# A change to a kernel

A Trainium2 kernel in raw Bass for eight cores. Each change is traced through the code before it is run; then its result is given, and at the end why.

## The inputs

From the reference program:

~~~python
D_MODEL = 1024
BATCH = 1
SEQ = 512
DEPTH = 1
CHUNK = 64
EPS = 1e-6
NEG_INF = -1e30
SSD_EXPAND = 2
D_SSD = SSD_EXPAND * D_MODEL
SSD_HEAD_DIM = 64
SSD_HEADS = D_SSD // SSD_HEAD_DIM
SSD_GROUPS = 4
SSD_STATE = 128
CONV_K = 4
CONV_DIM = D_SSD + 2 * SSD_GROUPS * SSD_STATE
ATTN_HEAD_DIM = 64
ATTN_HEADS = D_MODEL // ATTN_HEAD_DIM
ATTN_KV_HEADS = 4
ROPE_DIM = ATTN_HEAD_DIM // 4
ROPE_THETA = 500000.0
IDX_HEADS = 8
IDX_DIM = 64
DSA_MAX_TOPK = 256
QBLOCK = 128
IN_SIZES = (D_SSD, CONV_DIM, SSD_HEADS,
            ATTN_HEADS * ATTN_HEAD_DIM, ATTN_KV_HEADS * ATTN_HEAD_DIM, ATTN_KV_HEADS * ATTN_HEAD_DIM,
            IDX_HEADS * IDX_DIM, IDX_DIM, IDX_HEADS,
            D_MODEL, D_MODEL)
IN_DIM = sum(IN_SIZES)
PEER_HEADS = 8
PEER_TOPK = 16
N_KEYS = 128
N_EXPERTS = N_KEYS * N_KEYS
PEER_DKEY = 128
PEER_BLOCK = 128
kernel_name = "hybrid_ssd_dsa_peer_adaln_block"
~~~

The reference program's inputs, by name, type and shape, before any split over the cores:

~~~text
x: float32 [1, 512, 1024]
c: float32 [1, 1024]
positions: int32 [1, 512]
w_ada: float32 [1, 1024, 6144]
b_ada: float32 [1, 6144]
g_norm1: float32 [1, 1024]
g_norm2: float32 [1, 1024]
w_in: float32 [1, 1024, 9320]
conv_w: float32 [1, 4, 3072]
conv_b: float32 [1, 3072]
dt_bias: float32 [1, 32]
a_log: float32 [1, 32]
d_skip: float32 [1, 32]
g_ssd: float32 [1, 2048]
q_norm_g: float32 [1, 64]
k_norm_g: float32 [1, 64]
w_ssd_br: float32 [1, 2048, 1024]
w_attn_br: float32 [1, 1024, 1024]
w_out: float32 [1, 1024, 1024]
w_peer_q: float32 [1, 1024, 1024]
peer_subkeys: float32 [1, 8, 2, 128, 64]
peer_u: float32 [1, 16384, 1024]
peer_v: float32 [1, 16384, 1024]
~~~

## The kernel

This version passes the check below. Parts that the changes do not touch are left out, as marked.

~~~python
from contextlib import ExitStack
from itertools import islice
import numpy as np
import concourse.bass as bass
from concourse import mybir
P = 128
CORES = 8
T, D = 512, 1024
OWN = T // CORES
OWN0 = T - OWN
NT, NK = T // P, D // P
EPS = 1e-6
BIG = 1e30
SSD_H, SSD_P, SSD_G, SSD_N = 32, 64, 4, 128
D_SSD = SSD_H * SSD_P
NY = D_SSD // P
GH = SSD_H // SSD_G
NX = (D_SSD + 2 * SSD_G * SSD_N) // P
CONV_K = 4
AH, KVH, DH = 16, 4, 64
HH = AH // 2
IH = 8
TOPK = 128
ROT = 8
ROPE_THETA = 500000.0
PH, PK, NKEYS = 8, 16, 128
QH = PH // 2
C_Z, C_XS, C_B, C_C, C_DT = 0, 2048, 4096, 4608, 5120
C_Q, C_K, C_QI, C_KI, C_WI, C_G = 5152, 6176, 6688, 7200, 7264, 7272
NSMALL = SSD_H + DH + IH
CW = 512
UW = 1024
RING = 8
AC = 512
THIRD = 2 * D
SLOTS = QH * PK
TWO_PI = 2 * np.pi
# ... lines 38 to 40 left out
MAGIC = 12582912.0
PI_F = 3.1415925
OWN_PRODUCTS = ("z0", "z1", "gs", "ga")
ROW_TILES = (3, 8, 12)
ROWS_IN = (2, 2, 2, 1, 1, 3, 2, 3, 2, 3, 3, 3, 3, 0, 0, 0)
ROWS_TO = [2 + sum(ROWS_IN[:t]) for t in range(NY + 1)]
ROW_BLOCKS = (("U", 0), ("U", 1), ("V", 0), ("U", 2), ("V", 1), ("U", 3), ("V", 2), ("V", 3))
GATHERS = [(n, PK * j + i) for n, j in ROW_BLOCKS for i in range(PK)]
GATHER_AT = {g: i for i, g in enumerate(GATHERS)}
FIRST_ROUNDS = 6
ATTN0 = 6
TP_BANK = (2, 3, 4, 5, 6, 4, 5, 6, 7)
OUT_UNITS = [(n, j) for n in range(2) for j in (0, 2, 1, 3)]
def unit_names():
    u = []
    for k in range(NK // 2):
        u += [("ada0", 4 * k + i) for i in range(4)] + [("kv", k)]
    rows = iter([("row", j) for j in range(4 * NK)])
    tiles = iter([("b", j) for j in range(4)] + [(f"xs{b}", j) for b in range(SSD_G) for j in range(4)])
    u += [("qi", j) for j in range(4)] + [next(tiles)] + [("q", j) for j in range(4)] + [next(tiles)] + [("q", j) for j in range(4, 8)]
    u += [("c", 0), ("c", 1), next(tiles), ("c", 2), ("c", 3), next(tiles), next(tiles), next(rows), next(tiles), next(rows)]
    for t in range(NY):
        own = OWN_PRODUCTS[t // 4]
        u += list(islice(tiles, 1)) + [(own, 2 * (t % 4)), (own, 2 * (t % 4) + 1)] + list(islice(rows, ROWS_IN[t]))
    u += [("br_a", j) for j in range(8)] + [("br_s", j) for j in range(16)]
    u += [("out", 4 * n + j) for n, j in OUT_UNITS] + [("pq", j) for j in range(8)]
    return u
EARLY = [("br_a", 7), ("out", OUT_UNITS[0][1])]
SIDE = EARLY + [("br_s", j) for j in range(11, 16)]
ALL_UNITS = unit_names()
KV_UNITS = [u for u in ALL_UNITS if u[0] == "kv"]
UNITS = [u for u in ALL_UNITS if u not in SIDE and u not in KV_UNITS]
UNIT_AT = {n: i for i, n in enumerate(UNITS)}
VEC_ORDER = {u: i for i, u in enumerate(u for u in UNITS if u[0] == "ada0")}
ROW_ORDER = {u: i for i, u in enumerate(u for u in UNITS if u[0] == "row")}
SPLIT = {u: i for i, u in enumerate(u for u in UNITS if u[0] == "b" or u[0].startswith("xs"))}
PE_UNITS = [u for u in ALL_UNITS if u not in SPLIT and u not in VEC_ORDER and u not in ROW_ORDER and u not in KV_UNITS]
LAST = {u[0]: u for u in PE_UNITS}
PE_ORDER = {u: i for i, u in enumerate(u for u in PE_UNITS if LAST[u[0]] != u)}
PACK = (("b_ada", 2 * NK), ("g1", NK), ("mask", T), ("conv_w", NX * CONV_K), ("conv_b", NX), ("dt_bias", SSD_H), ("a_log", SSD_H),
        ("d_skip", SSD_H), ("q_g", DH), ("k_g", DH), ("mask_t", NT), ("pos", NT + 1))
PACK_AT = [(n, sum(w for _, w in PACK[:i]), w) for i, (n, w) in enumerate(PACK)]
PACK_W = sum(w for _, w in PACK)
PACK_1 = 3 * NK + T
class Steps:
    def __init__(self, eng, sem):
        self.eng, self.sem, self.n = eng, sem, 0
    def __call__(self, ins):
        ins.then_inc(self.sem, 1)
        self.n += 1
        return ins
    def wait(self, behind=0):
        if self.n > behind:
            self.eng.wait_ge(self.sem, self.n - behind)
def build(nc, A):
    F, R, U32, I32 = mybir.dt.float32, mybir.dt.float32r, mybir.dt.uint32, mybir.dt.int32
    ALU, ACT, AX = mybir.AluOpType, mybir.ActivationFunctionType, mybir.AxisListType
    BASE = 16512
    KB = 1024
    def at(name, shape, kb, dt=F):
        return nc.alloc_sbuf_tensor_at(name, shape, dt, offset=BASE + int(kb * KB))
    cpos = [64 * KB]
    def const(name, shape, dt=F):
        n = 4 * int(np.prod(shape[1:]))
        t = nc.alloc_sbuf_tensor_at(name, shape, dt, offset=BASE + cpos[0])
        cpos[0] += (n + 31) // 32 * 32
        assert cpos[0] <= 85 * KB, name
        return t
    hTh, hTl = at("hTh", [P, NK, T], 0, R), at("hTl", [P, NK, T], 16, R)
    ring = at("ring", [P, RING, UW], 32)
    ident, ones, tri, after = const("ident", [P, P]), const("ones", [P, P]), const("tri", [P, P]), const("after", [P, P])
    fold = const("fold", [P, P])
    eps = const("eps", [P, 1])
    iota16 = const("iota16", [P, PK])
    mod, cT = const("mod", [P, NK, 2]), const("cT", [P, NK])
    part, a1 = const("part", [P, 2, 2]), const("a1", [P, NK])
    pack = const("pack", [P, PACK_W])
    field = {n: pack[:, o:o + w] for n, o, w in PACK_AT}
    bada, g1 = field["b_ada"].rearrange("p (k i) -> p k i", i=2), field["g1"]
    convw, convb = field["conv_w"].rearrange("p (m k) -> p m k", k=CONV_K), field["conv_b"]
    dtb, alog, dskip, qg, kg = (field[n] for n in ("dt_bias", "a_log", "d_skip", "q_g", "k_g"))
    maskt, mask, posi = field["mask_t"], field["mask"], field["pos"].bitcast(I32)
    gssd = const("gssd", [P, D_SSD // 2])
    posf = const("posf", [P, NT + 1])
    h_last = const("h_last", [P, NK, P])
    cosT, sinT = const("cosT", [P, NT + 1, ROT]), const("sinT", [P, NT + 1, ROT])
    wS, eacs = const("wS", [P, NT, SSD_H]), const("eacs", [P, SSD_H // 2])
    wi = const("wi", [P, IH // 2])
    side0 = nc.alloc_sbuf_tensor_at("side0", [P, UW], F, offset=BASE + cpos[0])
    dt, ad, w_small = const("dt", [P, NT, SSD_H]), const("ad", [P, NT, SSD_H]), const("w_small", [P, NK, NSMALL])
    sm = const("sm", [P, 96])
    xT = at("xT", [P, NK, T], 85)
    kvw = at("kvw", [P, len(KV_UNITS), UW], 182)
    acc = at("acc", [P, 2, AC // 2], 133)
    cTz = at("cTz", [P, NK, 32], 143)
    xsq = at("xsq", [P, NK, T], 101)
    rms = at("rms", [P, T], 149)
    xdec = at("xdec", [P, NT, CW], 85)
    btok = at("btok", [P, NT, SSD_G, SSD_N], 101)
    bT = at("bT", [P, SSD_G, T], 109)
    cacc, xsl = at("cacc", [P, 2, T], 93), at("xsl", [P, 2, T], 97)
    yT = at("yT", [P, NY, OWN], 125)
    rows1 = at("rows1", [P, 2, CW], 129)
    gt1, sh2 = rows1[:, 0], rows1[:, 1]
    whi = at("whi", [P, 2, UW], 117, R)
    wlo = [at("wlo0", [P, UW], 137, R), at("wlo1", [P, UW], 145, R)]
    ada = [at("ada0", [P, UW], 133), at("ada1", [P, UW], 113)]
    st = at("st", [P, CW], 141)
    mT = at("mT", [P, SSD_H, OWN], 149)
    kk = at("kk", [P, NT, KVH + 1, DH], 157)
    qq = at("qq", [P, HH + IH // 2, DH], 162)
    vt = at("vt", [P, NT, KVH * DH], 165)
    kT = at("kT", [P, 2, T], 169)
    kiT = at("kiT", [P, T], 175)
    qT = at("qT", [P, HH // 2, P], 173)
    qiT = at("qiT", [P, 2, P], 177)
    mb = at("mb", [P, T], 180)
    y = at("y", [P, D_SSD // 2], 182)
    z = at("z", [P, D_SSD // 2], 186)
    rr = at("rr", [P, SSD_H, OWN], 182)
    gs, ga = at("gs", [P, CW], 190), at("ga", [P, CW], 192)
    attn = at("attn", [P, HH * DH], 194)
    ctok = at("ctok", [P, CW], 192)
    cacC = at("cacC", [P, SSD_G, OWN], 190)
    adz = at("adz", [P, 2 * NT - 1, SSD_H], 143)
    cC = at("cC", [P, SSD_G, OWN], 206)
    cbm = at("cbm", [P, SSD_G, OWN], 192)
    hsq = at("hsq", [P, NT * KVH + HH, DH], 196)
    rot = at("rot", [P, 4, 32, ROT], 202)
    spl = at("spl", [P, 4, P], 141)
    rl = at("rl", [P, 4, T], 149)
    sco, work = at("sco", [P, T], 196), at("work", [P, T], 198)
    selm, eqm, cum = at("selm", [P, T], 200), at("eqm", [P, T], 202), at("cum", [P, T], 204)
    pm, pexp, pts = at("pm", [P, 2, T], 196), at("pexp", [P, 2, T], 200), at("pts", [P, 2, NT, P], 109)
    ytmp, ysq = at("ytmp", [P, CW], 204), at("ysq", [P, CW], 204)
    rows2 = at("rows2", [P, 4, CW], 157)
    sc2, gt2, g2, xh = (rows2[:, i] for i in range(4))
    attnT = at("attnT", [P, 4, P], 194)
    side = [at("side1", [P, UW], 175), side0] + [at(f"side{2 + i}", [P, UW], kb) for i, kb in enumerate((109, 165, 169, 196, 200))]
    mg, mgt, mgT = at("mg", [P, CW], 173), at("mgt", [P, CW], 175), at("mgT", [P, 4, P], 178)
    x1, h2h, h2T = at("x1", [P, CW], 165), at("h2h", [P, CW], 167), at("h2T", [P, 4, P], 169)
    x1sq = at("x1sq", [P, CW], 171)
    gh, gT, sh2T = at("gh", [P, CW], 180), at("gT", [P, 4, P], 190), at("sh2T", [P, 4, P], 192)
    subk = at("subk", [P, PH, NKEYS], 149)
    pq, pqT = at("pq", [P, CW], 171), at("pqT", [P, QH, P], 173)
    sc = at("sc", [P, QH, 2, NKEYS], 182)
    h2 = at("h2", [P, D], 186)
    cand, eqa = at("cand", [P, PK, PK], 190), at("eqa", [P, PK, PK], 191)
    v8, i8 = at("v8", [P, QH, 2, PK], 193), at("i8", [P, QH, 2, PK], 193.5, U32)
    if8 = at("if8", [P, QH, 2, PK], 197.5)
    sv, ci = at("sv", [P, QH, PK], 194.25), at("ci", [P, QH, PK], 194.5, U32)
    cab, cabf = at("cab", [P, 2, 8], 194.75, U32), at("cabf", [P, 2, 8], 195)
    sel, idxf = at("sel", [P, 2, 8], 195.25), at("idxf", [P, SLOTS], 195.5)
    idx = at("idx", [P, SLOTS], 196, U32)
    gsm = at("gsm", [P, QH, 4], 196.25)
    gex, dots, gel, coef = (at(n, [P, SLOTS], 196.5 + 0.25 * i) for i, n in enumerate(("gex", "dots", "gel", "coef")))
    place = at("place", [P, 8, OWN], 198)
    outh = at("outh", [P, CW], 200)
    row_kb = [4 * i for i in range(8)] + [85 + 4 * i for i in range(11)] + [32 + 4 * i for i in range(RING)]
    rows = [at(f"row{i}", [P, D], kb) for i, kb in enumerate(row_kb)]
    NB, OVER_RING = len(row_kb), len(row_kb) - RING
    ctx = ExitStack()
    with ctx:
        bank = [ctx.enter_context(nc.psum_tensor(f"bank{i}", [P, 512], F)) for i in range(8)]
        def sem(name):
            return ctx.enter_context(nc.semaphore(name))
        unit_in = [sem(f"unit_in{i}") for i in range(RING)]
        row_in = [sem(f"row_in{i}") for i in range(NB)]
        c_in, x_in, subk_in = sem("c_in"), [sem(f"x_in{i}") for i in range(NK // 2)], sem("subk_in")
        first_in, small_in = sem("first_in"), sem("small_in")
        unit_used, ada_used = sem("unit_used"), sem("ada_used")
        act_step, dve_step, pool_step = sem("act_step"), sem("dve_step"), sem("pool_step")
        consts_made, cond_done, mod_mm, mod_out = sem("consts_made"), sem("cond_done"), sem("mod_mm"), sem("mod_out")
        ada_out, x_scaled = sem("ada_out"), sem("x_scaled")
        kv_hi, kv_lo = sem("kv_hi"), sem("kv_lo")
        late_in, row_mm, row_out, row_added = sem("late_in"), sem("row_mm"), sem("row_out"), sem("row_added")
        row_scaled, h_hi = sem("row_scaled"), sem("h_hi")
        h_lo, w_hi, w_lo = sem("h_lo"), sem("w_hi"), sem("w_lo")
        sq_done, sq_pair, ssq_done, mean_done = sem("sq_done"), sem("sq_pair"), sem("ssq_done"), sem("mean_done")
        root_done, h_ready = sem("root_done"), sem("h_ready")
        kv_done, kv_out, small_done, small_out = sem("kv_done"), sem("kv_out"), sem("small_done"), sem("small_out")
        qi_done, qi_out, q_done, q_out = sem("qi_done"), sem("qi_out"), sem("q_done"), sem("q_out")
        rope_arg, rope_done, k_ready, q_ready = sem("rope_arg"), sem("rope_done"), sem("k_ready"), sem("q_ready")
        sp_dve, sp_act, ad_done = sem("sp_dve"), sem("sp_act"), sem("ad_done")
        c_done, c_first, c_conv, c_ready = sem("c_done"), sem("c_first"), sem("c_conv"), sem("c_ready")
        tile_done, tile_first, conv_done, silu_done = sem("tile_done"), sem("tile_first"), sem("conv_done"), sem("silu_done")
        suf_done, suf_exp, seg_done, seg_exp = sem("suf_done"), sem("suf_exp"), sem("seg_done"), sem("seg_exp")
        cb_done, m_done, w_done = sem("cb_done"), sem("m_done"), sem("w_done")
        tp_done, tp_out = sem("tp_done"), sem("tp_out")
        ix_done, rl_done, ixs_done, fold_done, ixm_done = sem("ix_done"), sem("rl_done"), sem("ixs_done"), sem("fold_done"), sem("ixm_done")
        xt_done, xt_out, st_done, st_out, yo_done, y_out = sem("xt_done"), sem("xt_out"), sem("st_done"), sem("st_out"), sem("yo_done"), sem("y_out")
        own_done, own_out = sem("own_done"), sem("own_out")
        s_done, negmax, exp_done, pt_done = sem("s_done"), sem("negmax"), sem("exp_done"), sem("pt_done")
        pt_out, pv_done, attn_done = sem("pt_out"), sem("pv_done"), sem("attn_done")
        yz_done, ysq_done, yn_done = sem("yz_done"), sem("ysq_done"), sem("yn_done")
        yt_done, yt_out = sem("yt_done"), sem("yt_out")
        brs_done, bra_done, mg_done, quarters_done = sem("brs_done"), sem("bra_done"), sem("mg_done"), sem("quarters_done")
        quarters_out = sem("quarters_out")
        o_done, x1_done, x1_sq, ss2_done = sem("o_done"), sem("x1_done"), sem("x1_sq"), sem("ss2_done")
        h2_done, h2f_done, h2_out = sem("h2_done"), sem("h2f_done"), sem("h2_out")
        pq_done, pq_out, pqt_done, pqt_out = sem("pq_done"), sem("pq_out"), sem("pqt_done"), sem("pqt_out")
        sc_done, sc_out = sem("sc_done"), sem("sc_out")
        idx_ready, side_in, gexp_done, dot_done = sem("idx_ready"), sem("side_in"), sem("gexp_done"), sem("dot_done")
        gelu_done, coef_done = sem("gelu_done"), sem("coef_done")
        placed, row_used, out_made, out_done = sem("placed"), sem("row_used"), sem("out_made"), sem("out_done")
        block = ctx.enter_context(nc.Block())
        N_LATE = 3
        product_done = {"qi": (qi_done, 1), "q": (q_done, 1), "c": (c_done, 1),
                        "br_s": (brs_done, 2), "br_a": (bra_done, 1), "out": (o_done, 1)}
        for b, name in enumerate(OWN_PRODUCTS):
            product_done[name] = (own_done, b + 1)
        def unit(u):
            if u in KV_UNITS:
                return kvw[:, u[1]]
            return side[SIDE.index(u)][:] if u in SIDE else ring[:, UNIT_AT[u] % RING]
        def wait_unit(eng, u):
            if u in SIDE:
                eng.wait_ge(side_in, 16 * len(SIDE))
                return
            if u in KV_UNITS:
                eng.wait_ge(x_in[u[1]], 32)
                return
            i = UNIT_AT[u]
            eng.wait_ge(unit_in[i % RING], 16 * (i // RING + 1))
        def lo_hi(t, h):
            return t[64 * h:64 * h + 64]
        @block.sync
        def _(sp):
            sp.dma_start(cT[:], A["cT"]).then_inc(c_in, 16)
            def load(i):
                if i >= RING:
                    old = UNITS[i - RING]
                    if old in VEC_ORDER:
                        sp.wait_ge(ada_used, VEC_ORDER[old] + 1)
                    elif old in ROW_ORDER:
                        sp.wait_ge(row_added, ROW_ORDER[old] + 1)
                    elif old in SPLIT:
                        sp.wait_ge(w_lo, SPLIT[old] + 1)
                    elif old in PE_ORDER:
                        sp.wait_ge(unit_used, PE_ORDER[old] + 1)
                    else:
                        sp.wait_ge(*product_done[old[0]])
                sp.dma_start(ring[:, i % RING], A["units"][i]).then_inc(unit_in[i % RING], 16)
            x3 = A["xT"].rearrange("p (k t) -> p k t", k=NK)
            for k in range(0, NK, 2):
                sp.dma_start(xT[:, k:k + 2], x3[:, k:k + 2]).then_inc(x_in[k // 2], 16)
            for i in range(2):
                load(i)
            sp.dma_start(pack[:, 0:PACK_1], A["pack"][:, 0:PACK_1]).then_inc(first_in, 16)
            def load_kv(j):
                sp.wait_ge(x_in[j], 16)
                sp.dma_start(kvw[:, j], A["kv"][j]).then_inc(x_in[j], 16)
            load_kv(0)
            early = UNIT_AT["ada0", 2 * NK - 1] + 1
            for i in range(2, early):
                load(i)
                if i % 4 == 3 and i > 4:
                    load_kv(i // 4)
                if i == 7:
                    sp.wait_ge(c_in, 16)
                    sp.dma_start(pack[:, PACK_1:], A["pack"][:, PACK_1:]).then_inc(c_in, 16)
            sp.dma_start(w_small[:], A["w_small"].rearrange("p (k c) -> p k c", k=NK)).then_inc(small_in, 16)
            for i in range(early, len(UNITS)):
                if UNITS[i] == ("z0", 0):
                    sp.wait_ge(tp_out, 5)
                    sp.dma_start(gssd[:], A["g_ssd"]).then_inc(late_in, 16)
                    sp.dma_start(rows1[:], A["rows1"].rearrange("p (r c) -> p r c", r=2)).then_inc(late_in, 16)
                    sp.dma_start(rows2[:], A["rows2"].rearrange("p (r c) -> p r c", r=4)).then_inc(late_in, 16)
                if UNITS[i] == ("xs2", 0):
                    sp.wait_ge(tp_out, 9)
                    sp.wait_ge(ix_done, 4)
                    sp.wait_ge(cb_done, 1)
                    sp.wait_ge(w_done, 1)
                    for n in range(len(EARLY)):
                        sp.dma_start(side[n][:], A["side"][n]).then_inc(side_in, 16)
                if UNITS[i] == ("br_a", 2):
                    sp.wait_ge(pv_done, HH)
                    for n in range(len(EARLY), len(SIDE)):
                        sp.dma_start(side[n][:], A["side"][n]).then_inc(side_in, 16)
                if UNITS[i] == ("pq", 0):
                    sp.wait_ge(y_out, SSD_G)
                    sp.dma_start(subk[:], A["subkeys"].rearrange("p (h n) -> p h n", n=NKEYS)).then_inc(subk_in, 16)
# ... lines 323 to 345 left out
            def low_part(u):
                m = SPLIT[u]
                pool.wait_ge(w_hi, m + 1)
                pool.tensor_tensor(wlo[m % 2][:], unit(u), whi[:, m % 2].bitcast(F), ALU.subtract).then_inc(w_lo, 1)
# ... lines 350 to 385 left out
        def _(act):
# ... lines 387 to 397 left out
            def high_part(u):
                m = SPLIT[u]
                wait_unit(act, u)
                if m >= 2:
                    act.wait_ge(tile_done, m - 1)
                elif m:
                    act.wait_ge(kv_done, NK // 2 - 1 + NT)
                else:
                    act.wait_ge(kv_done, NK // 2 - 1)
                act.activation(whi[:, m % 2], unit(u), ACT.Copy).then_inc(w_hi, 1)
            tile_unit = list(SPLIT)
            def kv_high(j):
                wait_unit(act, ("kv", j))
                if j >= 2:
                    act.wait_ge(kv_done, j - 1)
                act.activation(whi[:, j % 2], unit(("kv", j)), ACT.Copy).then_inc(kv_hi, 1)
            def high(k):
                act.wait_ge(h_ready, k + 1)
                act.activation(hTh[:, k], xT[:, k], ACT.Copy).then_inc(h_hi, 1)
# ... lines 417 to 458 left out
            def first_tap(n):
                m = NY + n if n < 4 else n - 4
                act.wait_ge(tile_done, n + 1)
                if n >= 2:
                    act.wait_ge(silu_done, n - 1)
                act.activation(cacc[:, n % 2], bank[n % 2][:], ACT.Identity, scale=convw[:, m, 3:4],
                               bias=convb[:, m:m + 1]).then_inc(tile_first, 1)
                if 0 < n < len(tile_unit) - 2:
                    high_part(tile_unit[n + 2])
            def silu(n):
                act.wait_ge(conv_done, n + 1)
                if n >= 6:
                    act.wait_ge(xt_done, n - 5)
                act.activation(bT[:, n] if n < 4 else xsl[:, n % 2], cacc[:, n % 2], ACT.Silu).then_inc(silu_done, 1)
            tp_dst = [kT[:, 0], kT[:, 1], kiT[:], qT[:].rearrange("p j c -> p (j c)"), qiT[:].rearrange("p j c -> p (j c)")]
            tp_dst += [btok[:, k].rearrange("p g n -> p (g n)") for k in range(NT)]
            def tp_evac(n):
                act.wait_ge(tp_done, n + 1)
                w = 256 if n == 4 else 512
                act.activation(tp_dst[n], bank[TP_BANK[n]][:, 0:w], ACT.Copy).then_inc(tp_out, 1)
# ... lines 479 to 512 left out
            def scaled_row(j):
                if j % NK:
                    wait_unit(act, ("row", j))
                    act.activation(unit(("row", j)), unit(("row", j)), ACT.Copy, scale=cT[:, j % NK:j % NK + 1]).then_inc(row_scaled, 1)
# ... lines 517 to 522 left out
            def state_copy(g):
                act.wait_ge(st_done, g + 1)
                if g:
                    act.wait_ge(yo_done, g)
                act.activation(st[:], bank[5][:], ACT.Copy).then_inc(st_out, 1)
            def y_square(g):
                p0 = slice(64 * (g // 2), 64 * (g // 2) + 64)
                act.wait_ge(yz_done, g + 1)
                if g:
                    act.wait_ge(ysq_done, g)
                act.activation(ysq[p0], y[p0, CW * (g % 2):CW * (g % 2) + CW], ACT.Square,
                               accum_out=sm[p0, 64 + g:65 + g]).then_inc(ysq_done, 1)
            def y_sqrt(g):
                p0 = slice(64 * (g // 2), 64 * (g // 2) + 64)
                act.wait_ge(ysq_done, g + 1)
                act.activation(sm[p0, 72 + g:73 + g], sm[p0, 64 + g:65 + g], ACT.Sqrt, scale=1.0 / CW, bias=eps[p0]).then_inc(root_done, 1)
            def y_transposed(g):
                act.wait_ge(yt_done, g + 1)
                act.activation(yT[:, 4 * g:4 * g + 4].rearrange("p j t -> p (j t)"), bank[6][:, 0:256], ACT.Copy).then_inc(yt_out, 1)
            def own_product(i):
                dst = (z[:, 0:CW], z[:, CW:], gs[:], ga[:])[i]
                act.wait_ge(own_done, i + 1)
                act.activation(dst, bank[3][:], ACT.Silu if i < 2 else ACT.Sigmoid).then_inc(own_out, 1)
            for t in range(NY):
# ... lines 547 to 553 left out
                if a == HH + 1:
                    act.wait_ge(quarters_done, 1)
                    act.activation(attnT[:].rearrange("p j c -> p (j c)"), bank[4][:], ACT.Copy).then_inc(quarters_out, 1)
                if t and t % 4 == 0:
# ... lines 558 to 583 left out
            for i in range(2):
                act.wait_ge(quarters_done, 2 + i)
                act.activation(mgT[:, 2 * i:2 * i + 2].rearrange("p j c -> p (j c)"), bank[(5, 3)[i]][:, 256 * i:256 * i + 256],
                               ACT.Copy).then_inc(quarters_out, 1)
            act.wait_ge(quarters_done, 4)
            act.activation(sh2T[:].rearrange("p j c -> p (j c)"), bank[1][:], ACT.Copy).then_inc(quarters_out, 1)
            for i in range(2):
                act.wait_ge(x1_done, i + 1)
                act.activation(x1sq[:, 256 * i:256 * i + 256], x1[:, 256 * i:256 * i + 256], ACT.Square,
                               accum_out=sm[:, 80 + i:81 + i]).then_inc(x1_sq, 1)
                act.wait_ge(quarters_done, 5 + i)
                act.activation(gT[:, 2 * i:2 * i + 2].rearrange("p j c -> p (j c)"), bank[(5, 7)[i]][:, 256 * i:256 * i + 256],
                               ACT.Copy).then_inc(quarters_out, 1)
            act.wait_ge(ss2_done, 1)
            act.activation(sm[:, 82:83], bank[3][:, 0:1], ACT.Sqrt, scale=1.0 / D, bias=eps[:]).then_inc(root_done, 1)
            for j in range(QH):
                if j:
                    act.wait_ge(pq_done, j + 1)
                    act.activation(pq[:, j * P:(j + 1) * P], bank[j][:, 0:P], ACT.Copy).then_inc(pq_out, 1)
                act.wait_ge(pqt_done, j + 1)
                act.activation(pqT[:, j], bank[4 + j % 2][:, 0:P], ACT.Copy).then_inc(pqt_out, 1)
                if j == 0:
                    for i in range(2):
                        act.wait_ge(quarters_done, 7 + i)
                        act.activation(h2T[:, 2 * i:2 * i + 2].rearrange("p j c -> p (j c)"), bank[(1, 3)[i]][:, 256 * i:256 * i + 256],
                                       ACT.Copy).then_inc(quarters_out, 1)
# ... lines 610 to 618 left out
            def best_exp(j):
                act.wait_ge(idx_ready, 2 * j + 3)
                act.activation(gex[:, PK * j:PK * j + PK], sv[:, j], ACT.Exp, bias=gsm[:, j, 0:1],
                               accum_out=gsm[:, j, 1:2]).then_inc(gexp_done, 1)
            def gelu(j):
                act.wait_ge(dot_done, PK * j + PK)
                act.activation(gel[:, PK * j:PK * j + PK], dots[:, PK * j:PK * j + PK], ACT.Gelu).then_inc(gelu_done, 1)
            def places(j):
                act.wait_ge(coef_done, j + 1)
                for s in range(PK * j, PK * j + PK):
                    if s >= 8:
                        act.wait_ge(row_used, s - 7)
                    act.activation(place[:, s % 8], fold[:, 0:OWN], ACT.Copy, scale=coef[:, s:s + 1]).then_inc(placed, 1)
# ... lines 632 to 639 left out
        def _(dve):
            step = Steps(dve, dve_step)
            def do(ins):
                step(ins)
                step.wait()
            def normalise(k):
                step(dve.tensor_tensor(xT[:, k], xT[:, k], bank[7][:], ALU.mult))
            def kv_low(j):
                dve.wait_ge(kv_hi, j + 1)
                dve.tensor_tensor(wlo[j % 2][:], unit(("kv", j)), whi[:, j % 2].bitcast(F), ALU.subtract).then_inc(kv_lo, 1)
            def shifted(k):
                dve.scalar_tensor_tensor(xT[:, k], mask[:], mod[:, k, 0:1], xT[:, k], ALU.mult, ALU.add).then_inc(h_ready, 1)
            def low(k):
                dve.wait_ge(h_hi, k + 1)
                dve.tensor_tensor(hTl[:, k], xT[:, k], hTh[:, k].bitcast(F), ALU.subtract).then_inc(h_lo, 1)
# ... lines 655 to 722 left out
            NKH = NT * KVH
# ... lines 724 to 782 left out
            def conv(n):
                m = NY + n if n < 4 else n - 4
                dve.wait_ge(tile_first, n + 1)
                for k in range(1, CONV_K):
                    ins = dve.scalar_tensor_tensor(cacc[:, n % 2, k:], bank[n % 2][:, 0:T - k], convw[:, m, 3 - k:4 - k],
                                                   cacc[:, n % 2, k:], ALU.mult, ALU.add)
                    if k < CONV_K - 1:
                        do(ins)
                    else:
                        ins.then_inc(conv_done, 1)
            def index_scores():
                for n in range(4):
                    dve.wait_ge(rl_done, n + 1)
                    if n == 0:
                        ins = dve.tensor_scalar(sco[:], rl[:, 0], wi[:, 0:1], None, ALU.mult)
                    else:
                        ins = dve.scalar_tensor_tensor(sco[:], rl[:, n], wi[:, n:n + 1], sco[:], ALU.mult, ALU.add)
                    do(ins)
                dve.sem_inc(ixs_done, 1)
            def index_mask():
                dve.wait_ge(fold_done, 1)
                do(dve.tensor_tensor(sco[:], bank[6][:], mask[:], ALU.mult))
                dve.sem_inc(ixm_done, 1)
            def index_floor():
                do(dve.tensor_scalar(work[:], mask[:], -1.0, BIG, ALU.add, ALU.mult))
                do(dve.tensor_tensor(sco[:], sco[:], work[:], ALU.add))
# ... lines 809 to 825 left out
            def threshold():
                for h in range(2):
                    step(dve.tensor_copy(lo_hi(other, h), lo_hi(best, 1 - h)[:, ::-1]))
                step.wait()
                do(dve.tensor_tensor(other[:, 1:], best[:, 0:TOPK - 1], other[:, 1:], ALU.min))
                do(dve.tensor_reduce(sm[:, 7:8], work[:, T // 2 + TOPK - 1:], AX.X, ALU.max))
            def select():
                do(dve.tensor_scalar(selm[:], sco[:], sm[:, 7:8], 0.0, ALU.is_gt, ALU.add, accum_out=sm[:, 8:9]))
                do(dve.tensor_scalar(eqm[:], sco[:], sm[:, 7:8], None, ALU.is_equal))
                do(dve.tensor_tensor_scan(cum[:], eqm[:], eqm[:], 0.0, ALU.add, ALU.max))
                do(dve.tensor_scalar(sm[:, 9:10], sm[:, 8:9], -1.0, float(TOPK), ALU.mult, ALU.add))
            def select_rest():
                do(dve.scalar_tensor_tensor(cum[:], cum[:], sm[:, 9:10], eqm[:], ALU.is_le, ALU.mult))
                do(dve.tensor_tensor(selm[:], selm[:], cum[:], ALU.add))
                do(dve.tensor_scalar(mb[:], selm[:], -1.0, BIG, ALU.add, ALU.mult))
                do(dve.tensor_scalar(eqm[:], mask[:], -1.0, BIG, ALU.add, ALU.mult))
                do(dve.tensor_tensor(mb[:], mb[:], eqm[:], ALU.min))
            def mod_row(row, b, n):
                dve.wait_ge(row_mm, n)
                dve.tensor_tensor(row[:], bank[b][:], row[:], ALU.add).then_inc(row_out, 1)
            conv(0)
            dve.wait_ge(q_out, 1)
            head_norm([(qq[:, 0:HH], NKH)], NKH, HH, qg)
            dve.wait_ge(qi_out, 2)
            rope([(qq[:], NT, (KVH + 1) * NT)])
            dve.sem_inc(q_ready, 1)
            conv(1)
            for f in range(SSD_G):
                m = NX - SSD_G + f
                dve.wait_ge(c_first, 1 + SSD_G)
                for k in range(1, CONV_K):
                    ins = dve.scalar_tensor_tensor(cacC[:, f], bank[7][:, f * P + 64 - k:f * P + P - k],
                                                   convw[:, m, 3 - k:4 - k], cacC[:, f], ALU.mult, ALU.add)
                    if k < CONV_K - 1:
                        do(ins)
                    else:
                        ins.then_inc(c_conv, 1)
            index_scores()
            conv(2)
            index_mask()
            conv(3)
            index_floor()
            top_rounds(0, FIRST_ROUNDS)
            dve.wait_ge(suf_exp, 4)
            step(dve.tensor_tensor(wS[:, 0:3], wS[:, 0:3], dt[:, 0:3], ALU.mult))
            step(dve.tensor_tensor(wS[0:64, 3], wS[0:64, 3], dt[0:64, 3], ALU.mult))
            step(dve.tensor_copy(wS[64:128, 3], dt[64:128, 3]))
            step.wait()
            dve.sem_inc(w_done, 1)
            def own_pairs():
                dve.wait_ge(cb_done, 1)
                do(dve.tensor_tensor(cbm[64:128], bank[2][64:128, P:P + SSD_G * OWN].rearrange("p (g l) -> p g l", g=SSD_G),
                                     tri[64:128, 64:128].unsqueeze(1).to_broadcast([64, SSD_G, OWN]), ALU.mult))
                for g in range(SSD_G):
                    dve.wait_ge(seg_exp, g + 1)
                    m8 = mT[64:128, GH * g:GH * g + GH]
                    dve.tensor_tensor(m8, m8, cbm[64:128, g].unsqueeze(1).to_broadcast([64, GH, OWN]), ALU.mult).then_inc(m_done, 1)
            def state_in(n):
                g, f = n // 4, n % 4
                h0 = GH * g + 2 * f
                dve.wait_ge(xt_done, n + 1)
                if g:
                    dve.wait_ge(yo_done, g)
                if n == 0:
                    dve.wait_ge(w_done, 1)
                x4 = bank[2][:].rearrange("p (t h d) -> p t h d", t=NT, h=2)
                for t in range(NT):
                    step(dve.tensor_tensor(xdec[:, t, f * P:f * P + P].rearrange("p (h d) -> p h d", h=2), x4[:, t],
                                           wS[:, t, h0:h0 + 2].unsqueeze(2).to_broadcast([P, 2, SSD_P]), ALU.mult))
                p0, c, _ = group(g)
                step(dve.tensor_tensor(y[p0, c.start + f * P:c.start + f * P + P].rearrange("p (h d) -> p h d", h=2), x4[64:128, 3],
                                       dskip[64:128, h0:h0 + 2].unsqueeze(2).to_broadcast([64, 2, SSD_P]), ALU.mult))
                step.wait()
                dve.sem_inc(xt_out, 1)
            def group(g):
                p0 = slice(64 * (g // 2), 64 * (g // 2) + 64)
                return p0, slice(CW * (g % 2), CW * (g % 2) + CW), [sm[p0, c + g:c + g + 1] for c in (64, 68, 72, 76)]
            def y_in(g):
                p0, c, _ = group(g)
                q = g % 2
                dve.wait_ge(yo_done, g + 1)
                do(dve.tensor_tensor(ytmp[p0].rearrange("p (h d) -> p h d", d=SSD_P), bank[5][p0].rearrange("p (h d) -> p h d", d=SSD_P),
                                     eacs[p0, GH * q:GH * q + GH].unsqueeze(2).to_broadcast([64, GH, SSD_P]), ALU.mult))
                do(dve.tensor_tensor(ytmp[p0], bank[6][p0], ytmp[p0], ALU.add))
                do(dve.tensor_tensor(y[p0, c], y[p0, c], ytmp[p0], ALU.add))
                dve.sem_inc(y_out, 1)
                dve.wait_ge(own_out, q + 1)
                dve.tensor_tensor(y[p0, c], y[p0, c], z[p0, c], ALU.mult).then_inc(yz_done, 1)
            def y_norm(g):
                p0, c, (ss, ms, rt, rs) = group(g)
                dve.wait_ge(root_done, g + 4)
                do(dve.reciprocal(rs, rt))
                dve.wait_ge(late_in, 16 * N_LATE)
                dve.scalar_tensor_tensor(y[p0, c], y[p0, c], rs, gssd[p0, c], ALU.mult, ALU.mult).then_inc(yn_done, 1)
            def attention_out():
                dve.wait_ge(exp_done, HH)
                do(dve.reciprocal(sm[:, 32:40], sm[:, 24:32]))
                dve.wait_ge(pv_done, HH)
                dve.tensor_tensor(attn[:].rearrange("p (e j d) -> p e j d", e=2, j=4), bank[7][:].rearrange("p (e j d) -> p e j d", e=2, j=4),
                                  sm[:, 32:40].rearrange("p (j e) -> p e j", e=2).unsqueeze(3).to_broadcast([P, 2, 4, DH]),
                                  ALU.mult).then_inc(attn_done, 1)
            for t in range(NY):
                a = t - ATTN0
                if 0 <= a < HH:
                    dve.wait_ge(s_done, a + 1)
                    if a >= 2:
                        dve.wait_ge(exp_done, a - 1)
                    do(dve.tensor_tensor_reduce(out=pm[:, a % 2], in0=bank[4][:], in1=mb[:], scale=DH ** -0.5, scalar=-3e38,
                                                op0=ALU.add, op1=ALU.max, accum_out=sm[:, 8 + a:9 + a]))
                    dve.tensor_scalar(sm[:, 16 + a:17 + a], sm[:, 8 + a:9 + a], -1.0, None, ALU.mult).then_inc(negmax, 1)
                if a == HH:
                    attention_out()
                if t >= 6 and t % 4 == 2:
                    y_in((t - 6) // 4)
                if t >= 7 and t % 4 == 3:
                    y_norm((t - 7) // 4)
                if t == 0:
                    own_pairs()
                if t - 1 in ROW_TILES:
                    dve.wait_ge(late_in, 16 * N_LATE)
                    n = ROW_TILES.index(t - 1)
                    mod_row((gt1, sh2, sc2)[n], 6, n + 1)
                conv(4 + t)
                if t:
                    state_in(t - 1)
                if t < 3:
                    top_rounds(*(FIRST_ROUNDS + (TOPK // 8 - FIRST_ROUNDS) * n // 3 for n in (t, t + 1)))
                if t == 3:
                    threshold()
                    select()
                if t == 4:
                    select_rest()
            state_in(15)
            y_in(3)
            y_norm(3)
            dve.wait_ge(own_out, 4)
            dve.wait_ge(bra_done, 1)
            do(dve.tensor_tensor(mgt[:], bank[0][:], ga[:], ALU.mult))
            for i, c in enumerate((slice(0, 256), slice(256, CW))):
                dve.wait_ge(brs_done, i + 1)
                do(dve.tensor_tensor(mg[:, c], bank[1 + i][:, 0:256], gs[:, c], ALU.mult))
                dve.tensor_tensor(mg[:, c], mg[:, c], mgt[:, c], ALU.add).then_inc(mg_done, 1)
            mod_row(gt2, 7, 4)
            dve.wait_ge(row_out, 3)
            do(dve.scalar_tensor_tensor(sc2[:], sc2[:], 1.0, g2[:], ALU.add, ALU.mult))
            for i in range(2):
                c = slice(256 * i, 256 * i + 256)
                dve.wait_ge(*((o_done, 1) if i else (unit_used, PE_ORDER["out", 3] + 1)))
                do(dve.tensor_tensor(x1[:, c], bank[(6, 4)[i]][:, 0:256], gt1[:, c], ALU.mult))
                do(dve.tensor_tensor(x1[:, c], x1[:, c], xh[:, c], ALU.add))
                dve.sem_inc(x1_done, 1)
                do(dve.tensor_tensor(gh[:, c], x1[:, c], sc2[:, c], ALU.mult))
                dve.sem_inc(h2_done, 1)
            dve.wait_ge(root_done, 8)
            do(dve.reciprocal(sm[:, 83:84], sm[:, 82:83]))
            for c in (slice(0, 256), slice(256, CW)):
                dve.scalar_tensor_tensor(h2h[:, c], gh[:, c], sm[:, 83:84], sh2[:, c], ALU.mult, ALU.add).then_inc(h2_done, 1)
            dve.wait_ge(pq_done, 1)
            do(dve.tensor_copy(pq[:, 0:P], bank[2][:, 0:P]))
            dve.scalar_tensor_tensor(pq[:, 0:P], bank[0][:, 0:P], sm[:, 83:84], pq[:, 0:P], ALU.mult, ALU.add).then_inc(pq_out, 1)
            def best_of(j, b):
                src = [bank[6 + e][:, 0:NKEYS] for e in range(2)] if j == b == 0 else [sc[:, j, e] for e in range(2)]
                for e in range(2):
                    step(dve.max(v8[:, j, e, 8 * b:8 * b + 8], src[e]))
                step.wait()
                for e in range(2):
                    step(dve.max_index(i8[:, j, e, 8 * b:8 * b + 8], v8[:, j, e, 8 * b:8 * b + 8], src[e]))
                step.wait()
                step(dve.tensor_copy(if8[:, j, :, 8 * b:8 * b + 8], i8[:, j, :, 8 * b:8 * b + 8]))
            def sums(j, n):
                c = cand[:].rearrange("p a b -> p (a b)")[:, 0:n * n]
                do(dve.tensor_tensor(c.rearrange("p (a b) -> p a b", a=n), v8[:, j, 0, 0:n].unsqueeze(2).to_broadcast([P, n, n]),
                                     v8[:, j, 1, 0:n].unsqueeze(1).to_broadcast([P, n, n]), ALU.add))
                return c
            def pick(j, b, row, n, bits):
                o = slice(8 * b, 8 * b + 8)
                do(dve.max(sv[:, j, o], row))
                do(dve.max_index(ci[:, j, o], sv[:, j, o], row))
                step(dve.tensor_scalar(cab[:, 0], ci[:, j, o], bits, None, ALU.logical_shift_right))
                do(dve.tensor_scalar(cab[:, 1], ci[:, j, o], n - 1, None, ALU.bitwise_and))
                do(dve.tensor_copy(cabf[:], cab[:]))
                q = eqa[:].rearrange("p a b -> p (a b)")[:, 0:PK * n]
                q3 = q.rearrange("p (a b) -> p a b", a=PK)
                q4 = q.rearrange("p (e k j) -> p e k j", e=2, k=8)
                do(dve.tensor_tensor(q3, cabf[:].rearrange("p e k -> p (e k)").unsqueeze(2).to_broadcast([P, PK, n]),
                                     iota16[:, 0:n].unsqueeze(1).to_broadcast([P, PK, n]), ALU.is_equal))
                do(dve.tensor_tensor(q4, q4, if8[:, j, :, 0:n].unsqueeze(2).to_broadcast([P, 2, 8, n]), ALU.mult))
                do(dve.tensor_reduce(sel[:].rearrange("p e k -> p (e k)"), q3, AX.X, ALU.add))
                c = slice(PK * j + 8 * b, PK * j + 8 * b + 8)
                do(dve.scalar_tensor_tensor(idxf[:, c], sel[:, 0], float(NKEYS), sel[:, 1], ALU.mult, ALU.add))
                if j == b == 0:
                    c = slice(1, 8)
                dve.tensor_copy(idx[:, c], idxf[:, c]).then_inc(idx_ready, 1)
            def choose_first(j):
                if j:
                    dve.wait_ge(sc_out, 2 * j + 2)
                else:
                    dve.wait_ge(sc_done, 1)
                best_of(j, 0)
                if j == 0:
                    step.wait()
                    dve.sem_inc(h2_done, 1)
                    do(dve.scalar_tensor_tensor(idxf[:, 0:1], if8[:, 0, 0, 0:1], float(NKEYS), if8[:, 0, 1, 0:1], ALU.mult, ALU.add))
                    dve.tensor_copy(idx[:, 0:1], idxf[:, 0:1]).then_inc(idx_ready, 1)
                pick(j, 0, sums(j, 8), 8, 3)
            def choose_rest(j):
                if j == 0:
                    dve.wait_ge(sc_out, 2)
                for e in range(2):
                    step(dve.match_replace(sc[:, j, e], v8[:, j, e, 0:8], sc[:, j, e], -3e38))
                step(dve.tensor_scalar(gsm[:, j, 0:1], sv[:, j, 0:1], -1.0, None, ALU.mult))
                step.wait()
                best_of(j, 1)
                row = sums(j, PK)
                do(dve.match_replace(row, sv[:, j, 0:8], row, -3e38))
                pick(j, 1, row, PK, 4)
            def choose(j):
                choose_first(j)
                choose_rest(j)
            def products(j):
                if j == 0:
                    dve.wait_ge(h2_out, 2)
                for s in range(PK * j, PK * j + PK):
                    n = GATHER_AT["U", s]
                    dve.wait_ge(row_in[n % NB], 16 * (n // NB + 1))
                    r = rows[n % NB][:]
                    dve.tensor_tensor_reduce(out=r, in0=r, in1=h2[:], scale=1.0, scalar=0.0, op0=ALU.mult, op1=ALU.add,
                                             accum_out=dots[:, s:s + 1]).then_inc(dot_done, 1)
            def weights(j):
                c = slice(PK * j, PK * j + PK)
                dve.wait_ge(gexp_done, j + 1)
                do(dve.reciprocal(gsm[:, j, 2:3], gsm[:, j, 1:2]))
                dve.wait_ge(gelu_done, j + 1)
                dve.scalar_tensor_tensor(coef[:, c], gel[:, c], gsm[:, j, 2:3], gex[:, c], ALU.mult, ALU.mult).then_inc(coef_done, 1)
            choose(0)
            choose(1)
            products(0)
            choose(2)
            weights(0)
            products(1)
            choose(3)
            weights(1)
            products(2)
            weights(2)
            products(3)
            weights(3)
            dve.wait_ge(row_used, SLOTS)
            do(dve.tensor_tensor(outh[:], bank[2][:], gt2[:], ALU.mult))
            dve.tensor_tensor(outh[:], outh[:], x1[:], ALU.add).then_inc(out_made, 1)
        @block.tensor
        def _(pe):
            pe.wait_ge(consts_made, 1)
            pe.wait_ge(sq_pair, 1)
            for t in range(NT):
                ins = pe.matmul(bank[7][:, t:t + 1], xsq[:, 0, t * P:(t + 1) * P], ones[:, 0:1], start=True, stop=True)
            ins.then_inc(ssq_done, 1)
            def mod_row(r, b):
                pe.wait_ge(row_added, NK * (r + 1))
                for h in range(2):
                    ins = pe.matmul(lo_hi(bank[b], h), ones[:, 0:64], ada[r % 2][:, CW * h:CW * h + CW], start=True, stop=True)
                ins.then_inc(row_mm, 1)
            def free(name, j, ins):
                ins.then_inc(product_done[name][0] if LAST[name] == (name, j) else unit_used, 1)
            def pair(name, j, units, lhs, b, width=CW):
                wait_unit(pe, (name, j))
                n = UW // (2 * width)
                w = unit((name, j)).rearrange("p (k h c) -> p k h c", k=n, h=2)
                for a in range(n):
                    k = n * (j % units) + a
                    for h in range(2):
                        ins = pe.matmul(lo_hi(b, h)[:, 0:width], lhs(k), w[:, a, h], start=(k == 0), stop=(k == n * units - 1))
                free(name, j, ins)
            own = lambda k: h_last[:, k, P - OWN:]
            def ada_unit(n, i):
                wait_unit(pe, ("ada0", 4 * n + i))
                w = unit(("ada0", 4 * n + i)).rearrange("p (f k c) -> p f k c", f=2, k=2)
                for f in range(2):
                    for k in range(2):
                        r = 64 * f + 32 * k
                        ins = pe.matmul(bank[5 + n % 2][r:r + 32, 0:AC // 2], cTz[:, 2 * i + f], w[:, f, k], start=(i == 0), stop=(i == 3))
                ins.then_inc(ada_used, 1)
            def ada_first(k):
                for i in range(2):
                    wait_unit(pe, ("ada0", 2 * k + i))
                    w = unit(("ada0", 2 * k + i)).rearrange("p (f c) -> p f c", f=4)
                    for f in range(4):
                        ins = pe.matmul(bank[5 - k][32 * f:32 * f + 32, 0:AC // 2], cTz[:, 4 * i + f], w[:, f], start=(i == 0), stop=(i == 1))
                    ins.then_inc(ada_used, 1)
            def ada_group(n):
                if n >= 2:
                    pe.wait_ge(mod_out, n)
                for i in range(4):
                    ada_unit(n, i)
            def columns(b, s):
                for i in range(2):
                    ins = pe.transpose(b[:, AC // 2 + i * P:AC // 2 + i * P + P], acc[:, s, i * P:i * P + P], ident[:])
                ins.then_inc(mod_mm, 1)
            def mod_cols(n):
                pe.wait_ge(ada_out, n + 2)
                columns(bank[5 + n % 2], n % 2)
# ... lines 1126 to 1258 left out
            def x_t(n):
                pe.wait_ge(silu_done, 4 + n + 1)
                if n:
                    pe.wait_ge(xt_out, n)
                else:
                    pe.wait_ge(m_done, 1)
                for t in range(NT):
                    ins = pe.transpose(bank[2][:, t * P:(t + 1) * P], xsl[:, n % 2, t * P:(t + 1) * P], ident[:])
                ins.then_inc(xt_done, 1)
            def state(g):
                pe.wait_ge(xt_out, 4 * g + 4)
                if g:
                    pe.wait_ge(y_out, g)
                else:
                    pe.wait_ge(tp_out, 9)
                for t in range(NT):
                    n = 64 if t == 3 else P
                    ins = pe.matmul(bank[5][:], btok[0:n, t, g], xdec[0:n, t], start=(t == 0), stop=(t == NT - 1))
                ins.then_inc(st_done, 1)
# ... lines 1278 to 1289 left out
            def y_t(g):
                p0 = slice(64 * (g // 2), 64 * (g // 2) + 64)
                pe.wait_ge(yn_done, g + 1)
                for f in range(4):
                    c = CW * (g % 2) + P * f
                    ins = pe.transpose(bank[6][:, OWN * f:OWN * f + OWN], y[p0, c:c + P], ident[p0, p0])
                ins.then_inc(yt_done, 1)
            def scores(n):
                if n:
                    pe.wait_ge(pt_out, n)
                else:
                    pe.wait_ge(tp_out, 9)
                e = slice(64 * (n % 2), 64 * (n % 2) + 64)
                for h in range(2):
                    ins = pe.matmul(lo_hi(bank[4], h), qT[e, n // 2, 64 * h:64 * h + 64], kT[e, h], start=True, stop=True)
                ins.then_inc(s_done, 1)
            def weights_t(n):
                pe.wait_ge(exp_done, n + 1)
                for t in range(NT):
                    ins = pe.transpose(bank[4][:, t * P:(t + 1) * P], pexp[:, n % 2, t * P:(t + 1) * P], ident[:])
                ins.then_inc(pt_done, 1)
            def values(n):
                pe.wait_ge(pt_out, n + 1)
                e, j = n % 2, n // 2
                for h in range(2):
                    o = lo_hi(bank[7], h)[:, (4 * e + j) * DH:(4 * e + j + 1) * DH]
                    kv = 2 * h + e
                    for t in range(NT):
                        ins = pe.matmul(o, pts[:, n % 2, t, 64 * h:64 * h + 64], vt[:, t, kv * DH:(kv + 1) * DH],
                                        start=(t == 0), stop=(t == NT - 1))
                ins.then_inc(pv_done, 1)
            def quarters(o, src, js=range(4)):
                for j in js:
                    ins = pe.transpose(o[:, j * P:(j + 1) * P], src[:, j * P:(j + 1) * P], ident[:])
                ins.then_inc(quarters_done, 1)
            def by_quarter(x):
                return lambda k: x[:, k % 4, 64 * (k // 4):64 * (k // 4) + 64]
# ... lines 1327 to 1376 left out
            def br_s(j, parts):
                wait_unit(pe, ("br_s", j))
                w = unit(("br_s", j)).rearrange("p (h c) -> p h c", h=2)
                for i in parts:
                    for h in range(2):
                        ins = pe.matmul(lo_hi(bank[1 + i], h)[:, 0:256], yT[:, j], w[:, h, 256 * i:256 * i + 256], start=(j == 0), stop=(j == 15))
                if 1 in parts:
                    free("br_s", j, ins)
                return ins
# ... lines 1386 to 1407 left out
            def query(j, i, src, o):
                wait_unit(pe, ("pq", 2 * j + i))
                w = unit(("pq", 2 * j + i)).rearrange("p (k h c) -> p k h c", k=4, h=2)
                for a in range(4):
                    k = 4 * (a // 2) + 2 * i + a % 2
                    for h in range(2):
                        ins = pe.matmul(lo_hi(o, h)[:, 0:P], by_quarter(src)(k), w[:, a, h], start=(k == 0), stop=(k == NK - 1))
                return ins
# ... lines 1416 to 1422 left out
            def head_query(j, i):
                pe.wait_ge(quarters_out, 7 + i)
                ins = query(j, i, h2T, bank[j])
                if i:
                    ins.then_inc(pq_done, 1)
            def query_t(j):
                pe.wait_ge(pq_out, j + 1)
                pe.transpose(bank[4 + j % 2][:, 0:P], pq[:, j * P:(j + 1) * P], ident[:]).then_inc(pqt_done, 1)
            def key_scores(j):
                pe.wait_ge(pqt_out, j + 1)
# ... lines 1433 to 1480 left out
def lay_out(inp):
# ... lines 1482 to 1484 left out
    def block(w):
        return [w[256 * j:256 * j + 256].reshape(2, P, CW).transpose(1, 0, 2).reshape(P, UW) for j in range(NK // 2)]
    def tiles(w):
        return [w[:, P * j:P * j + P].reshape(NK, P, P).transpose(1, 0, 2).reshape(P, UW) for j in range(4)]
    def pair(lo, hi):
        width = lo.shape[1]
        n = UW // (2 * width)
        w = np.stack([lo, hi], axis=1)
        return [w[n * P * j:n * P * (j + 1)].reshape(n, P, 2, width).transpose(1, 0, 2, 3).reshape(P, UW)
                for j in range(w.shape[0] // (n * P))]
    def halves(w):
        n = w.shape[1] // 2
        return pair(w[:, :n], w[:, n:])
# ... lines 1498 to 1503 left out
    heads = a["w_peer_q"][0].reshape(2, 2, 2, P, 2, QH, P).transpose(5, 1, 3, 0, 2, 4, 6)
    parts["pq"] = [heads[j, i].reshape(P, UW) for j in range(QH) for i in range(2)]
    for b in range(SSD_G):
        parts[f"xs{b}"] = tiles(cols(C_XS + CW * b))
# ... lines 1508 to 1537 left out
        at = np.zeros(T, pos.dtype)
# ... lines 1539 to 1548 left out
def kernel(**inputs):
# ... lines 1550 to 1553 left out
    aps = {n: nc.dram_tensor(n, v.shape, mybir.dt.from_np(v.dtype), kind="ExternalInput").ap() for n, v in maps[0].items()}
    aps["out"] = nc.dram_tensor("out", (P, CW), mybir.dt.float32, kind="ExternalOutput").ap()
# ... lines 1556 to 1560 left out
~~~

## The check

Each version is built for the chip and then run in the instruction-level simulator with its race detector on. The run must end, and the outputs must be finite and agree with the reference within bounds. A version can fail by a data race, a semaphore race, a deadlock, NaN or inf, wrong values, a read of memory that it has not written, or a refusal by the build. The simulator fills memory that was never written with NaN and refuses most reads of bytes that still belong to an earlier tile.

## Change 1, to the kernel above

~~~diff
--- before.py
+++ after.py
@@ -976,12 +976,13 @@
                 dve.sem_inc(x1_done, 1)
                 do(dve.tensor_tensor(gh[:, c], x1[:, c], sc2[:, c], ALU.mult))
                 dve.sem_inc(h2_done, 1)
+            dve.wait_ge(quarters_done, 6)
+            do(dve.tensor_copy(pq[:, 0:P], bank[2][:, 0:P]))
             dve.wait_ge(root_done, 8)
             do(dve.reciprocal(sm[:, 83:84], sm[:, 82:83]))
             for c in (slice(0, 256), slice(256, CW)):
                 dve.scalar_tensor_tensor(h2h[:, c], gh[:, c], sm[:, 83:84], sh2[:, c], ALU.mult, ALU.add).then_inc(h2_done, 1)
             dve.wait_ge(pq_done, 1)
-            do(dve.tensor_copy(pq[:, 0:P], bank[2][:, 0:P]))
             dve.scalar_tensor_tensor(pq[:, 0:P], bank[0][:, 0:P], sm[:, 83:84], pq[:, 0:P], ALU.mult, ALU.add).then_inc(pq_out, 1)
             def best_of(j, b):
                 src = [bank[6 + e][:, 0:NKEYS] for e in range(2)] if j == b == 0 else [sc[:, j, e] for e in range(2)]
~~~

### Trace

1. The diff has one hunk, in two parts. The added part puts `dve.wait_ge(quarters_done, 6)` and `do(dve.tensor_copy(pq[:, 0:P], bank[2][:, 0:P]))` after the two x1/gh trips and before `dve.wait_ge(root_done, 8)`. The removed part takes the same copy from behind `dve.wait_ge(pq_done, 1)`. It touches `pq[:, 0:128]`, bank 2 columns 0 to 127, `quarters_done`, and the position relative to `root_done` and `pq_done`. No shape or dtype changes.

2. Legality: the copy is fp32, PSUM to SBUF, on VectorE, 128 partitions by 128 columns. It has one PSUM input, and the operands are the same as before. That is allowed.

3. Can the new wait be met? Printed ACT waits number the events: 1 for attnT, 2 and 3 for mgT, 4 for sh2T, 5 and 6 for gT from banks 5 and 7, 7 and 8 for h2T. Event 6 transposes the second half of `gh`, whose last producer is the i=1 trip, announced by `dve.sem_inc(h2_done, 1)`. Both trips precede the new wait. Events 7 and 8 concern h2h, which comes later. The target of 6 needs nothing that DVE produces after it, so no cycle appears. All printed increments come from `quarters` on the PE, so the semaphore has a single incrementing engine there.

4. Does bank 2 hold the finished product at event 6? The removed place was covered by `pq_done` 1. The source is the head-0 query, combined in `pq = bank[0]*rs + bank[2]`. By that algebra bank 2 carries the shift product from `sh2T`, and bank 0 the product from `gT`. `sh2T` is evacuated by ACT after event 4, before its x1 waits, so the PE could issue the bank 2 matmuls before the gh transposes. The Trainium skill on TensorE says MATMULs start and complete in program order, so event 6 would cover them in that case. The lines that issue them are left out, so this point rests on no printed line either way.

5. Are earlier users of bank 2 clear? `br_s` part 1 writes bank 2 columns 0 to 255, and DVE reads them in the `mg` loop, earlier on its own queue behind `brs_done` 2. After the copy, the next use of bank 2 is the head-2 query and later the output. Moving the read earlier only lengthens its distance from those.

6. What else occupies the destination bytes? `pq` is `at("pq", [P, CW], 171)`, from 171 to 173 KB. `x1sq = at("x1sq", [P, CW], 171)` has the same range. ACT writes it with `act.activation(x1sq[:, 256 * i:256 * i + 256], ..., ACT.Square, ...).then_inc(x1_sq, 1)`. At i=0 this covers columns 0 to 255, which includes all of `pq[:, 0:128]`. At i=1 it covers columns 256 to 511, which are disjoint from the copy.

7. What ordered the i=0 Square before the copy in the old version? ACT performs Square 0, gT evacuation 0, Square 1, gT evacuation 1, then waits for `ss2_done` and increments `root_done`. DVE waited `root_done` 8 before the copy. The sum uses both accumulator columns 80 and 81 behind `x1_sq`, so that chain put both squares before `pq` was written. The new copy stands ahead of this wait.

8. Does `quarters_done` 6 replace the chain? The DVE facts before it are `x1_done` and `h2_done`, which DVE gives out itself; they do not report ACT's progress. Event 6 reads `gh`, not `x1sq`, and writes bank 7, while event 5 writes bank 5. The separate banks mean event 6 needs no evacuation of event 5 for space. A path would exist if the PE waited on `x1_sq` or `quarters_out` 5 between events 5 and 6, since ACT increments `quarters_out` 5 only behind Square 0. No printed line shows such a wait.

9. Correction on strength: timing would usually let Square 0 finish, because DVE still has the i=1 trip to do. That is not an order, and the race detector judges orders. `x1sq` itself is read by nobody, so the conflict is write against write, and a late Square would overwrite the shift product.

10. `sm[:, 83:84]` and the final multiply-add still follow `root_done` 8 and `pq_done` 1, and `do` completes the copy before it. The same-engine read of `pq` is closed by that step wait.

11. Weighing: deadlock and legality close. The bank 2 producer is plausible at event 6. The riskiest access is the DVE write of `pq[:, 0:128]` over `x1sq[:, 0:256]`, for which the printed lines lose the only shown order. The forecast is a data race on the bytes at 171 KB, with a real chance that an omitted PE wait closes it.

Verdict before the run: it fails with a data race (chance of passing: 42 in 100).

### Result

The version failed with a data race.

~~~text
RaceCondition: Single-core race (core 0)
WRITE(pq_149) without proper synchronization with prior op WRITE(x1sq_144) which is Activation instruction #211, but this WRITE is only synchronized with Activation instructions through #210.
Prior Instruction I-1665 : ACT Activation wait:S[x1_done]>=1 out=[dt.float32@x1sq_144_set:[[512, 128], [1, 256]], dt.float32@sm_76_set+80:[[96, 128], [1, 1]]] in=[dt.float32@x1_141_set:[[512, 128], [1, 256]], 0, 1, 0] func=ActivationFunctionType.Square  update:S[x1_sq]++1
Current Instruction I-2685 : DVE TensorCopy wait:S[quarters_done]>=6 out=[dt.float32@pq_149_set:[[512, 128], [1, 128]]] in=[dt.float32@bank2_set:[[512, 128], [1, 128]]]  update:S[dve_step]++1
~~~

## Trying a fix

Steps 6 to 8 found this fault. I-2685 is the moved copy into `pq_149` behind `quarters_done` 6; I-1665, Activation #211, is Square 0 writing `x1sq_144`. DVE is ordered only through #210. The repair can supply `x1_sq` 1; Square 1 writes disjoint columns.

~~~diff
--- before.py
+++ after.py
@@ -978,4 +978,5 @@
                 dve.sem_inc(h2_done, 1)
             dve.wait_ge(quarters_done, 6)
+            dve.wait_ge(x1_sq, 1)
             do(dve.tensor_copy(pq[:, 0:P], bank[2][:, 0:P]))
             dve.wait_ge(root_done, 8)
~~~

The added wait orders Square 0, with its write of `x1sq[:, 0:256]`, before the copy into `pq[:, 0:128]`. Square 0 needs `x1_done` 1, which DVE has already given, and the second increment follows the first on ACT, so neither a deadlock nor a semaphore race is expected. The remaining risk is that the PE lines that fill bank 2 are left out, and event 6 may not cover them. The message names only the write, which favours a pass. Chance of passing: 87 in 100.

The patched version passed the check.

The run confirms that `x1_sq` 1 closes the reported race and that `quarters_done` 6 suffices for the bank 2 read in this check; the patched version was not run on a chip. The patch cures the fault: the copy is ordered after Square 0 and still stands ahead of `root_done` 8 and `pq_done` 1. It gives up only the freedom of the copy to overlap Square 0.

## Why change 1 failed

The deciding rule, that two writes to shared bytes need an order, comes from the message and the code. Before the change, `dve.wait_ge(root_done, 8)` stood ahead of the copy, and ACT issues that increment after both Squares and after `ss2_done`.

On a chip the engines are unsynchronized by the Trainium skill's overview page, so a late Square would replace the shift product by squares. The code allows this harm; not run, and timing would make it rare.

The trace in hindsight. The trace's forecast was right, and steps 6 to 8 decided it. Step 8 left one doubt open, a PE wait on `x1_sq` or `quarters_out` 5 between events 5 and 6. The message settles it: no such wait gave the copy an order after Square 0.

Step 9 is right that the conflict is write against write, but its reason, "`x1sq` itself is read by nobody, so", does not carry it. The printed lines show no reader but leave PE code out, and the conflict is write against write because both instructions write, whatever reads `x1sq`.

Steps 4 and 8 rested on left-out PE lines. Step 4's doubt over bank 2 at event 6 is eased by the patched version, which keeps that wait and that read and passed the check.

To carry over. When a write moves ahead of a wait, look up every name whose bytes overlap its destination, also one that starts at another offset. Check that the remaining waits order it after each earlier read or write of those bytes by another engine or a DMA, even if what was written there is scratch.
